# A change to a kernel

A Trainium2 kernel in raw Bass. Each change is traced through the code before it is run; then its result is given, and at the end why.

## The inputs

From the reference program:

~~~python
D_MODEL = 1024
BATCH = 1
SEQ = 512
DEPTH = 2
GRID_W = 64
CTX_LEN = 256
N_EVEN = (DEPTH + 1) // 2
N_ODD = DEPTH // 2
RNN_WIDTH = D_MODEL // 2
LRU_HEADS = 8
LRU_HEAD_DIM = RNN_WIDTH // LRU_HEADS
LRU_CONV = 4
LRU_C = 8.0
LRU_A_MIN = 0.9
LRU_A_MAX = 0.999
HYENA_WIDTH = D_MODEL // 2
HYENA_ORDER = 2
HYENA_SHORT_CONV = 3
FILTER_EMB = 33
FILTER_HIDDEN = 64
HYENA_DECAY_TARGET = 1e-2
HYENA_FAST_PCT = 0.3
HYENA_SLOW_PCT = 1.5
HYENA_SHIFT = 0.05
IN_WIDTH = 2 * RNN_WIDTH + (HYENA_ORDER + 1) * HYENA_WIDTH
CONF_KERNEL = 31
N_EXPERTS = 16
EC_CAPACITY = 2
EXPERT_FF = 1024
N_MOD = 6
EPS = 1e-6
DEPTH_2 = 1
N_MIXERS = 4
MIX_WIDTH = 256
HEAD_DIM = 64
N_HEADS = 4
NORM_EPS = 1e-6
NEG_INF = -1e30
GDN_CONV = 4
GDN_CHUNK = 64
SG_CHUNK = 128
SG_GROUPS = 4
SG_GROUP_DIM = MIX_WIDTH // SG_GROUPS
RWKV_DECAY_RANK = 64
RWKV_A_RANK = 64
RWKV_GN_EPS = 64e-5
RW_WIDTH = 3 * MIX_WIDTH + RWKV_DECAY_RANK + RWKV_A_RANK
NSA_KV_DIM = HEAD_DIM
NSA_CMP_LEN = 32
NSA_SEL_BLOCK = 64
def setup_inputs(seed=0):
    out = dict(first_inputs(seed))
    for name, value in second_inputs(seed + 1).items():
        if name != "x":
            out[name + "_2"] = value
    return out
def setup_inputs(seed=0):
    import zlib
    import numpy as np
    out = dict(_drawn_inputs(seed))
    spreads = {}
    factors = {'conv_a_b': 2.772,
     'lru_br': 51.932,
     'lru_bi': 27.395,
     'conv_b_b': 6.671,
     'filt_freq': 2.904,
     'cf_b1': 8.0,
     'cf_dw_b': 7.293,
     'cf_ln_b': 8.0,
     'cf_b2': 8.0,
     'sg_ln_gain_2': 4.685,
     'sg_ln_bias_2': 32.819,
     'sg_b_s_2': 3.004,
     'rw_w_up_2': 3.293,
     'rw_a0_2': 5.545,
     'rw_k_k_2': 136.26,
     'rw_k_a_2': 3.283,
     'rw_gn_bias_2': 8.0,
     'nsa_cmp_pos_2': 4.99,
     'gdn_norm_2': 2.736,
     'rw_gn_gain_2': 2.978}
    for name, (base, spread) in spreads.items():
        noise = np.random.default_rng([zlib.crc32(name.encode()), seed]).standard_normal(out[name].shape)
        drawn = base * np.exp(spread * noise) if base else spread * noise
        out[name] = jnp.asarray(drawn.astype(out[name].dtype))
    for name, factor in factors.items():
        out[name] = (out[name] * factor).astype(out[name].dtype)
    return out
~~~

## The kernel

This version passes the check below. Parts that the changes do not touch are left out, as marked.

~~~python
import itertools
import math
import numpy as np
import concourse.bass as bass
from concourse import mybir
F32 = mybir.dt.float32
ALU = mybir.AluOpType
ACT = mybir.ActivationFunctionType
AXX = mybir.AxisListType.X
P = 128
T = 512
D = 1024
KD = D // P
NT = T // P
TC = 256
NE = 16
NPAIR = NE // 2
CAP = 2 * T // NE
FF = 1024
# ... lines 20 to 31 left out
NCMP = T // 16 - 1
SLOPES = [2.0 ** (-8.0 * (h + 1) / 4) for h in range(4)]
NRING = 9
# ... lines 35 to 37 left out
HALVES = [slice(0, 64), slice(64, 128)]
# ... lines 39 to 63 left out
def shape_constants():
# ... lines 65 to 95 left out
    put("cdist", cd.reshape(P, -1))
# ... lines 97 to 109 left out
def dft_constants():
# ... lines 111 to 119 left out
    fwd = fwd.reshape(2, P, 2 * T).transpose(1, 0, 2).reshape(P, -1)
    inv = inv.reshape(2 * NT, P, half).transpose(1, 0, 2).reshape(P, -1)
# ... lines 122 to 124 left out
    folded = folded.reshape(2, P, 2 * T).transpose(1, 0, 2).reshape(P, -1)
# ... lines 126 to 133 left out
    win = win.reshape(NT, P, RW).transpose(1, 0, 2).reshape(P, -1)
    return [np.ascontiguousarray(a.astype(np.float32)) for a in (fwd, inv, folded, z.T, win)]
class Kernel:
    def __init__(self, nc, a, known):
        self.nc, self.a, self.known, self.counted = nc, a, known, {}
        self.sems, self.count = {}, {}
# ... lines 140 to 142 left out
        self.X = sb("residual", [P, KD, T])
        self.H = sb("normed", [P, KD, T])
# ... lines 145 to 147 left out
        self.MOD = sb("mods", [P, 2, 48, 2])
# ... lines 149 to 156 left out
        self.bank = [nc.alloc_psum_tensor(f"bank{i}", [P, 512], F32) for i in range(8)]
        self.base = -(-nc.sbuf_base // 32) * 32
    def sem(self, name):
        if name not in self.sems:
            self.sems[name] = self.nc.alloc_semaphore(name)
            self.count[name] = 0
        return self.sems[name]
    def up(self, sem, name=None, step=1):
        s = self.sem(sem)
        self.count[sem] += step
        if name is not None:
            assert name not in self.counted, name
            self.counted[name] = (sem, self.count[sem])
        return s, step
    def at(self, name):
        sem, value = self.known[name] if self.known else ("vector", 1)
        return self.sem(sem), value
    def vec(self, ins, name=None):
        ins.then_inc(*self.up("vector", name))
        self.nc.vector.wait_ge(self.sems["vector"], self.count["vector"])
    def act(self, ins, name=None):
        ins.then_inc(*self.up("scalar", name))
        self.nc.scalar.wait_ge(self.sems["scalar"], self.count["scalar"])
    def mm(self, out, lhsT, rhs, start=True, stop=True):
        return self.nc.tensor.matmul(out, lhsT, rhs, start=start, stop=stop, skip_group_check=True)
    def turn(self, out, in_, n=P):
        return self.nc.tensor.transpose(out, in_, self.con("ident", 0, n, 0, n))
# ... lines 184 to 189 stand in the diff
    def con(self, name, i=0, n=None, p0=0, p1=P):
        o = COFF[name] + i
        return self.C[p0:p1, o:o + (n if n is not None else dict(CONST)[name] - i)]
    def blocks(self, name, i):
# ... lines 194 to 222 left out
def most_of(filler):
    for n in itertools.count():
# ... lines 225 to 227 left out
def strips_tensor(k, name, c, kd, src, b):
    t = k.nc.tensor
    t.wait_ge(*k.at(f"{name}.sq{c}"))
    for g in range(4):
        ins = k.mm(k.bank[b][32 * g:32 * g + 32, 0:P], k.con("ones", 0, 32), src[:, g * P:(g + 1) * P], c == 0, c == kd - 1)
    ins.then_inc(*k.up("tensor", f"{name}.sum{c}"))
def square_scalar(k, name, c, dst, src, ready, scale=1.0):
    k.nc.scalar.wait_ge(*k.at(ready))
    k.act(k.nc.scalar.activation(dst, src, ACT.Square, scale=scale), f"{name}.sq{c}")
# ... lines 237 to 257 left out
def modulated_vector(k, name, norm, b, src, slot, dst):
    v = k.nc.vector
    v.wait_ge(*k.at(f"{norm}.spread"))
    for c in range(KD):
        k.vec(v.scalar_tensor_tensor(out=dst(c), in0=src(c), scalar=k.GA[:, slot, c:c + 1], in1=k.bank[b][:, :],
# ... lines 263 to 275 left out
        k.act(k.nc.scalar.activation(dst(c), dst(c), ACT.Identity, bias=shift(c)), f"{name}.shifted{c}")
def gain_vector(k, slot, norm, off, layer, scale_chunk, r=0):
    v = k.nc.vector
    k.vec(v.tensor_scalar(k.GA[:, slot, :], k.MOD[:, layer, scale_chunk:scale_chunk + 8, r], 1.0, None, ALU.add))
# ... lines 280 to 282 left out
def project_steps(k, name, sources, free=(None, None)):
    p = k.nc.sync
    for i, src in enumerate(sources):
        last = f"{name}.mm{i - 2}" if i >= 2 else free[i]
        if last:
            p.wait_ge(*k.at(last))
        p.dma_start(k.W[:, i % 2, :, :], src).then_inc(*k.up(f"w{i % 2}", f"{name}.w{i}", 16))
        yield
def project_tensor(k, name, n_chunks, rhs, n, behind=None, ready=None):
# ... lines 292 to 322 left out
def pairs_tensor(k, f, name, x, n_pairs, behind, ready=None):
    t = k.nc.tensor
    def product(dst, w, y, start=True):
# ... lines 326 to 380 left out
    def add(x, y, e, done=None):
# ... lines 382 to 407 left out
def dwconv_vector(k, dst, src, n, wname, w0, stride, ntap, lead, bname=None, b0=0, name=None):
    v, last = k.nc.vector, [j for j in range(ntap) if j != lead][-1]
# ... lines 410 to 434 left out
        k.vec(v.scalar_tensor_tensor(out=tmp3, in0=tmp3, scalar=1.0 / d, in1=tmp2, op0=ALU.add, op1=ALU.mult))
    k.vec(v.scalar_tensor_tensor(out=tmp, in0=tmp3, scalar=1.0, in1=tmp, op0=ALU.add, op1=ALU.mult))
    k.vec(v.tensor_scalar(x, x, 0.0, None, ALU.max))
    k.vec(v.scalar_tensor_tensor(out=x, in0=tmp, scalar=2.0, in1=x, op0=ALU.mult, op1=ALU.add), f"{name}.softplus")
# ... lines 439 to 443 left out
ROWS = [(layer, n) for layer in range(2) for n in range(24)]
NEARLY = 4 * KD
def adaln_sync(k, wm, lo, hi, free=()):
    p, slots = k.nc.sync, wm.shape[1]
    for n in range(lo, hi):
        layer, j = ROWS[n]
# ... lines 450 to 453 left out
        src = k.a["w_mod"][layer].rearrange("(k p) c -> k p c", p=P)[j % KD][:, (j // KD) * 2048:(j // KD + 1) * 2048]
        p.dma_start(wm[:, (n - lo) % slots, :], src).then_inc(*k.up(f"wm{lo}_{(n - lo) % slots}", f"ad.w{n}", 16))
# ... lines 456 to 476 left out
        ins = k.turn(k.bank[4 + g % 2][:, j * P:(j + 1) * P], rows[:, j * P:(j + 1) * P])
# ... lines 478 to 492 left out
def mods_vector(k, g):
    v, layer, i = k.nc.vector, g // 3, g % 3
# ... lines 495 to 507 left out
        self.both = at.sb("filt_both", [P, RW])
        self.hid = at.sb("hidden", [P, 2, T])
        self.back = at.sb("hidden_back", [P, T // 2])
# ... lines 511 to 517 left out
class Mixer:
    def __init__(self, k):
        at = Place(k.nc, k.base)
# ... lines 521 to 528 left out
        self.slot = lru.sb("lru_slots", [P, 2, 2, 3, T])
        more = lru.then()
# ... lines 531 to 551 left out
def data_loads(k, m):
# ... lines 553 to 555 left out
    s.dma_start(k.X[:, :, :], a["x_fm"].rearrange("p (k t) -> p k t", k=KD)).then_inc(*k.up("x_in", "x.in", 16))
    s.dma_start(f.folded[:, :, :], a["folded"].rearrange("p (k t) -> p k t", k=2)).then_inc(*k.up("folded", "sp.folded", 16))
def filter_hidden_tensor(k, f, layer):
    t = k.nc.tensor
    t.wait_ge(*k.at(f"sp.w{layer + 1}"))
# ... lines 561 to 602 left out
def taps_tensor(k, f, o):
    t, bank = k.nc.tensor, k.bank
    for n in range(2):
        t.wait_ge(*k.at(f"sp.both{o}"))
        if n == 0 and o == 0:
            t.wait_ge(*k.at("sp.back"))
# ... lines 609 to 621 left out
    t, bank = k.nc.tensor, k.bank
# ... lines 623 to 646 left out
    k.vec(v.scalar_tensor_tensor(out=dst, in0=q, scalar=-c1, in1=dst, op0=ALU.mult, op1=ALU.add))
    k.vec(v.scalar_tensor_tensor(out=dst, in0=q, scalar=-(2 * math.pi - c1), in1=dst, op0=ALU.mult, op1=ALU.add))
    k.vec(v.tensor_scalar(dst, dst, 3.1415925, -3.1415925, ALU.min, ALU.max), name)
def opening_vector(k, m, f):
    v, bank, SPL = k.nc.vector, k.bank, k.SPL
# ... lines 652 to 700 left out
    v, bank, q, parts = k.nc.vector, k.bank, f.q, f.parts
# ... lines 702 to 719 left out
    k.vec(k.nc.vector.scalar_tensor_tensor(out=dst, in0=src, scalar=k.GA[:, slot, c:c + 1], in1=r, op0=ALU.mult, op1=ALU.mult),
          f"{name}.scaled{c}")
# ... lines 722 to 776 left out
def block_tensor(k, n, b, last=None):
    t = k.nc.tensor
    t.wait_ge(*k.at(f"in{n}.w"))
    if last:
        t.wait_ge(*k.at(last))
    for c in range(KD):
        ins = k.mm(k.bank[b][:, :], k.W[:, n % 2, c, :], k.H[:, c, :], c == 0, c == KD - 1)
# ... lines 784 to 790 left out
        ins = k.mm(k.bank[6][:, 0:TC], k.W[:, n % 2, c, :], m.xc[:, c, :], c == 0, c == KD - 1)
# ... lines 792 to 798 left out
    t, bank = k.nc.tensor, k.bank
# ... lines 800 to 807 left out
    s, bank = k.nc.scalar, k.bank
# ... lines 809 to 827 left out
    k.vec(v.scalar_tensor_tensor(out=s, in0=a, scalar=1.0, in1=s, op0=ALU.add, op1=ALU.mult))
    k.vec(v.scalar_tensor_tensor(out=h, in0=a, scalar=1.0, in1=h, op0=ALU.add, op1=ALU.mult))
# ... lines 830 to 847 left out
    t, bank = k.nc.tensor, k.bank
# ... lines 849 to 862 left out
    t, bank = k.nc.tensor, k.bank
# ... lines 864 to 874 left out
    v, bank, kf, sd = k.nc.vector, k.bank, m.kf, m.sd
# ... lines 876 to 887 left out
def hyena_back_tensor(k, m, o):
    t, bank = k.nc.tensor, k.bank
    t.wait_ge(*k.at("hy.idft"))
    t.wait_ge(*k.at(f"hy{o}.product{NT - 1}"))
    for c in range(KR):
# ... lines 893 to 896 left out
        ins.then_inc(*k.up("tensor", f"hy{o}.back{c}"))
def hyena_out_vector(k, m, o, c):
    v, z, b = k.nc.vector, m.pr[:, 8 + c, :], k.bank[c]
    front, back = z[:, 0:T // 2], z[:, T - 1:T // 2 - 1:-1]
    bias = k.vector_of("filt_bias", 4 * o + c)
    v.wait_ge(*k.at(f"hy{o}.back{c}"))
    k.vec(v.scalar_tensor_tensor(out=front, in0=front, scalar=bias, in1=b[:, 0:TC], op0=ALU.mult, op1=ALU.add))
    k.vec(v.scalar_tensor_tensor(out=back, in0=back, scalar=bias, in1=b[:, 0:TC], op0=ALU.mult, op1=ALU.add))
# ... lines 905 to 923 left out
        ins = k.mm(k.bank[4 + i % 4][:, :], out_weights(k, m, i % 3)[:, c, :], m.pr[:, 4 + c, :], c == 0, c == KD - 1)
# ... lines 925 to 948 left out
        k.vec(v.scalar_tensor_tensor(out=k.X[:, i, :], in0=k.bank[4 + i % 4][:, :], scalar=k.MOD[:, 0, 16 + i, 0:1],
                                     in1=k.X[:, i, :], op0=ALU.mult, op1=ALU.add), f"wo.out{i}")
ROWS_BEHIND = (5, 7, 9, 11, 13, 14, 15)
ROWS_WITH = {7: 1, 9: 1, 11: 1, 13: 1, 15: 1, 16: 1, 17: 2, 18: 1}
def mixer0_sync(k, m, experts):
# ... lines 954 to 971 left out
    p.dma_start(k.C[:, NFIRST:], a["consts"][:, NFIRST:]).then_inc(*k.up("consts_more", "consts.more", 16))
# ... lines 973 to 978 left out
    p.dma_start(k.X[:, :, :], a["x_fm"].rearrange("p (k t) -> p k t", k=KD)).then_inc(*k.up("x_in", "x.again", 16))
    out_sync(k, m, experts)
def mixer0_tensor(k, m, experts):
    t = k.nc.tensor
    first = adaln_tensor(k, m.filters.wm, k.cs, 0, KD, k.mrow)
    second = adaln_tensor(k, m.filters.wm, k.cs, KD, 2 * KD, k.mrow)
# ... lines 985 to 1016 left out
    t.wait_ge(*k.at("consts.more"))
    fence(k, "layer0", "tensor")
def mixer0_vector(k, m, experts):
# ... lines 1020 to 1060 left out
    v.wait_ge(*k.at("consts.more"))
# ... lines 1062 to 1065 left out
def mixer0_scalar(k, m):
# ... lines 1067 to 1079 left out
    for c in range(KD):
        square_scalar(k, "e0.n", c, k.H[:, c, :], k.X[:, c, :], f"wo.out{c}")
    s.wait_ge(*k.at("consts.more"))
    fence(k, "layer0", "scalar")
NEARLIER = 4
class Experts:
    def __init__(self, k, layer):
        L, at = f"_{layer}", Place(k.nc, k.base)
        self.layer, self.name = layer, f"e{layer}"
        ring = at.sb("experts" + L, [P, NRING - 2, 4, FF])
# ... lines 1090 to 1096 left out
        self.pt, self.tok = k.R, k.mrow
# ... lines 1098 to 1100 left out
        self.yy = at.sb("y" + L, [P, D])
        self.pm0 = self.yy[:, 0:512].rearrange("p (n e c) -> p n e c", n=NT, e=2)
# ... lines 1103 to 1107 left out
        self.rg = (at if layer else top).sb("router_gain" + L, [P, KD + 1, 32])
        late = Place(k.nc, k.mixed)
        assert at.next <= late.next
        spare = late.sb("spare" + L, [P, 4, FF])
        self.hst = late.sb("hs_t" + L, [P, 2, 4, P])
        assert layer == 0 or late.next <= k.nc.sbuf_usable_end
        self.xs = k.W[:, 1, :, :]
        self.ring = [spare[:, :, :]] + [ring[:, n, :, :] for n in range(NRING - 2)]
# ... lines 1116 to 1134 stand in the diff
        c = slice(2 * h, 2 * h + 2)
        k.nc.sync.dma_start(dst[:, c, :], src[:, c, :]).then_inc(*k.up(f"half{h}{n % 2}", f"{m.name}.w{n}.{h}", 16))
def experts_sync(k, m, first):
    p, last = k.nc.sync, len(m.order)
    for n in range(first, last - 2):
        if n in m.halved:
            for h in range(2):
                p.wait_ge(*k.at(f"{m.name}.begun" if h == 0 else m.used(n - NRING)))
                unit_sync(k, m, n, h)
            continue
# ... lines 1145 to 1159 stand in the diff
    gain_vector(k, 2, "norm2_g", 8 * m.layer, m.layer, 32)
    k.vec(v.memset(m.rg[:, :, :], 0.0))
    k.vec(v.memset(m.rg[:, KD, NE:32], 1.0))
    v.wait_ge(*k.at(f"{m.name}.router"))
    shift = k.MOD[:, m.layer, 24:24 + KD, 0].unsqueeze(2).broadcast_to([P, KD, NE])
# ... lines 1165 to 1168 left out
def route_sums_tensor(k, m, c, squares):
# ... lines 1170 to 1173 left out
    for left, src in ((m.rg[:, c, :], k.X[:, c, :]), (m.rg[:, KD, :], squares)):
        for g in range(4):
            ins = k.mm(b[32 * g:32 * g + 32, 0:P], left, src[:, g * P:(g + 1) * P], c == 0 and src is not squares,
                       c == KD - 1 and src is squares)
    if c == 0:
        ins = k.mm(b[:, P:P + NE], k.con("ones"), m.sh[:, :], False, True)
    ins.then_inc(*k.up("tensor", f"{m.name}.n.sum{c}"))
def route_tensor(k, m):
    t, bank, name = k.nc.tensor, k.bank, m.name
# ... lines 1183 to 1187 left out
        ins = k.turn(bank[2][0:NE, n * P:(n + 1) * P], m.pb[:, n, :])
# ... lines 1189 to 1197 left out
def tokens_tensor(k, m, n):
    t = k.nc.tensor
    for h in range(2):
        if n >= 2:
            t.wait_ge(*k.at(f"{m.name}.ht{n - 2}.{h}"))
        for c in range(4):
            ins = k.turn(k.bank[4 + (2 * n + h) % 4][:, c * P:(c + 1) * P], k.X[:, 4 * h + c, n * P:(n + 1) * P])
        ins.then_inc(*k.up("tensor", f"{m.name}.h_tm{n}.{h}"))
def route_scalar(k, m):
    s, bank, name = k.nc.scalar, k.bank, m.name
# ... lines 1208 to 1212 left out
    for n in range(NT):
# ... lines 1214 to 1217 left out
        s.dma_start(k.a[f"rows{m.layer}"][n * P:(n + 1) * P, :], m.ht[:, n, :]).then_inc(*k.up(f"{name}.rows{n}", f"{name}.kept{n}", 16))
def route_vector(k, m):
    v, bank, name, SM = k.nc.vector, k.bank, m.name, k.SM
# ... lines 1221 to 1232 left out
    k.vec(v.memset(m.pt[:, :], 1.0))
# ... lines 1234 to 1244 left out
    k.vec(v.tensor_tensor_scan(wk[:, 0, :], m.pt[0:NE, :], wk[:, 1, :], 0.0, ALU.mult, ALU.add), f"{name}.ranks")
# ... lines 1246 to 1249 left out
def tell_vector(k, m):
    v = k.nc.vector
    k.vec(v.tensor_tensor_scan(m.tok[:, :], m.pt[:, :], m.pt[:, :], -1.0, ALU.mult, ALU.add))
# ... lines 1253 to 1260 left out
def places_tensor(k, m, i):
    t, b = k.nc.tensor, k.bank[7 if i else 5]
    t.wait_ge(*k.at(f"{m.name}.told" if i < 2 else f"{m.name}.pick{i}"))
    for n in range(NT):
        ins = k.mm(b[:, 0:NE + 1], picked(m, i)[:, n, :, :].rearrange("p e c -> p (e c)"), m.told[:, n, :], n == 0, n == NT - 1)
    ins.then_inc(*k.up("tensor", f"{m.name}.found{i}"))
def places_vector(k, m, i):
# ... lines 1268 to 1272 left out
    for e, r in enumerate(HALVES):
        k.vec(v.tensor_copy(g[r, 1:2], b[r, 2 * i + e:2 * i + e + 1]), f"{m.name}.gate{i}" if e else None)
def give_vector(k, m, i):
    g = m.gate[:, i % 2, :]
    k.vec(k.nc.vector.tensor_scalar(m.pt[:, :], m.tok[:, :], g[:, 0:1], g[:, 1:2], ALU.is_equal, ALU.mult), f"{m.name}.pt{i}")
def fetched(i):
    return i >= NPAIR - NFETCH
def rows_of(m, i):
    return m.ht[:, i - (NPAIR - NFETCH), :]
def rows_pool(k, m):
# ... lines 1283 to 1285 left out
    for i in range(NPAIR - NFETCH, NPAIR):
        g.wait_ge(*k.at(f"{m.name}.place{i}"))
        if i == NPAIR - NFETCH:
            g.wait_ge(*k.at(f"{m.name}.gather{i - 1}.1"))
        g.indirect_dma_start(rows_of(m, i), None, k.a[f"rows{m.layer}"], bass.IndirectOffsetOnAxis(m.place[:, 0:1], 0)).then_inc(
            *k.up(f"{m.name}.fetched{i}", f"{m.name}.xr{i}", 16))
def gather_tensor(k, m, i, h):
    t, b = k.nc.tensor, k.bank[6 + h]
    t.wait_ge(*k.at(f"{m.name}.gate{i}" if i else f"{m.name}.pick0"))
    if fetched(i):
        t.wait_ge(*k.at(f"{m.name}.xr{i}"))
    for c in range(4 * h, 4 * h + 4):
        dst = b[:, (c % 4) * P:(c % 4 + 1) * P]
        if fetched(i):
            ins = k.turn(dst, rows_of(m, i)[:, c * P:(c + 1) * P])
        else:
            for n in range(NT):
                ins = k.mm(dst, m.ht[:, n, c * P:(c + 1) * P], picked(m, i)[:, n, :, :], n == 0, n == NT - 1)
    ins.then_inc(*k.up("tensor", f"{m.name}.gather{i}.{h}"))
def gather_scalar(k, m, i, h):
    k.nc.scalar.wait_ge(*k.at(f"{m.name}.gather{i}.{h}"))
    for c in range(4 * h, 4 * h + 4):
# ... lines 1308 to 1328 stand in the diff
def up_vector(k, m, i, e):
    v = k.nc.vector
    v.wait_ge(*k.at(f"{m.name}.silu{i}.{e}"))
    k.vec(v.tensor_tensor(m.hs[:, e, :], m.hs[:, e, :], k.bank[3 - 2 * e][:, :], ALU.mult), f"{m.name}.hs{i}.{e}")
def hidden_tensor(k, m, i, e):
    t, bank = k.nc.tensor, k.bank
    t.wait_ge(*k.at(f"{m.name}.hs{i}.{e}"))
    for c in range(4):
        ins = k.turn(bank[2 + e][:, c * P:(c + 1) * P], m.hs[:, e, c * P:(c + 1) * P])
    ins.then_inc(*k.up("tensor", f"{m.name}.hidden{i}.{e}"))
# ... lines 1339 to 1389 stand in the diff
        if more:
            gather_tensor(k, m, i + 1, 0)
        hidden_tensor(k, m, i, 1)
        if i:
# ... lines 1394 to 1401 stand in the diff
    route_vector(k, m)
    pick_vector(k, m, 0)
    pick_vector(k, m, 1)
    tell_vector(k, m)
    for i in range(NPAIR):
        if i and i + 1 < NPAIR:
# ... lines 1408 to 1410 left out
        if i + 1 < NPAIR:
# ... lines 1412 to 1422 left out
    scatter_vector(k, m, NPAIR - 1)
    fence(k, m.name, "vector")
def experts_scalar(k, m, behind):
# ... lines 1426 to 1429 left out
    for i in range(NPAIR):
        up_scalar(k, m, i, 0)
        up_scalar(k, m, i, 1)
        hidden_scalar(k, m, i, 0)
        if i + 1 < NPAIR:
            gather_scalar(k, m, i + 1, 0)
# ... lines 1436 to 1446 stand in the diff
    def __init__(self, k):
        at = Place(k.nc, k.base)
        self.wm = at.sb("cf_wmod", [P, 14, 2048])
# ... lines 1450 to 1471 left out
def mixer1_tensor(k, m, experts):
    t, bank = k.nc.tensor, k.bank
    spread_tensor(k, "c0", 2)
    rows = adaln_tensor(k, m.wm, k.cs, NEARLY, len(ROWS), m.rows)
    def means(i):
        if i % 2 and i > 1:
            strips_tensor(k, "cm", i // 2 - 1, KD, m.y[:, i // 2 - 1, :], 3)
    project_tensor(k, "c1", 2 * KD, lambda c: k.H[:, c, :], T, means, "c0.shifted")
    for _ in range(KD):
        next(rows)
    strips_tensor(k, "cm", KD - 1, KD, m.y[:, KD - 1, :], 3)
# ... lines 1483 to 1485 left out
    for c in range(KD):
        strips_tensor(k, "cn", c, KD, k.H[:, c, :], 6)
# ... lines 1488 to 1500 left out
def mixer1_scalar(k, m):
    s = k.nc.scalar
    strips_scalar(k, "c0")
    modulate_scalar(k, "c0", lambda c: k.MOD[:, 1, c, 0:1], lambda c: k.H[:, c, :])
# ... lines 1505 to 1516 left out
    for i in range(1, KD // 2 + 1):
        if i < KD // 2:
            pair_scalar(k, m.fast, "c2", i)
        for c in (2 * i - 2, 2 * i - 1):
            square_scalar(k, "e1.n", c, m.y[:, c, :], k.X[:, c, :], f"c2.out{c}")
    fence(k, "layer1", "scalar")
def mixer1_vector(k, m, experts):
    v, bank, u, gs = k.nc.vector, k.bank, m.u, m.gs
    gain_vector(k, 0, "norm1_g", 8, 1, 8)
    strips_vector(k, "c0", KD, 3)
    modulated_vector(k, "c0", "c0", 2, lambda c: k.X[:, c, :], 0, lambda c: k.H[:, c, :])
# ... lines 1528 to 1570 left out
        at = Place(k.nc, k.base)
# ... lines 1572 to 1587 left out
        self.at, self.til, self.qt, self.aq, self.kh = (d.sb("delta_" + n, [P, 4, T]) for n in ("at", "til", "qt", "aq", "kh"))
        self.bv, self.aak, self.ark, self.vv, self.kv = (d.sb("delta_" + n, [P, 2, T]) for n in ("bv", "aak", "ark", "v", "kv"))
        self.lam = d.sb("delta_lam", [P, 4, NCH])
        self.z3, self.up = self.ys[:, 4, :], self.ys[:, 5, 0:256]
# ... lines 1592 to 1605 left out
        self.pt = n.sb("scores_t", [P, 2, 8 * P])
# ... lines 1607 to 1622 left out
    t, H = k.nc.tensor, k.H
    def product(dst, w, x, start=True):
# ... lines 1625 to 1680 left out
    v, H, ft, early = k.nc.vector, k.H, m.ft, early_vector(k, m)
# ... lines 1682 to 1733 left out
        k.vec(v.scalar_tensor_tensor(out=y, in0=lw, scalar=k.vector_of("rw_mu_2", c), in1=y, op0=ALU.mult, op1=ALU.add),
              f"rw.mixed{c}")
# ... lines 1736 to 1761 left out
ORDER = [NPROJ + 8 * q + m for m in range(KD) for q in range(4)]
# ... lines 1763 to 1765 left out
class Gates:
    def __init__(self, k, m):
        PJ = m.pj
# ... lines 1769 to 1798 left out
        ins = k.mm(b[:, :], w[:, c, :], k.H[:, c, :], c == 0, c == KD - 1)
# ... lines 1800 to 1804 left out
    t, H, a, b = k.nc.tensor, k.H, k.bank[3], k.bank[7]
    w0, w1 = g.w[i % 2][:, 0, :, :], g.w[i % 2][:, 1, :, :]
    def product(dst, w, x, start=True):
# ... lines 1808 to 1928 left out
    v, H, t = k.nc.vector, k.H, g.t
# ... lines 1930 to 1947 left out
def masked(k, dst, ps, mask, name=None):
# ... lines 1949 to 1951 left out
def head_sums_tensor(k, name, after, src, b):
    k.nc.tensor.wait_ge(*k.at(after))
    k.mm(k.bank[b][:, :], k.con("blk1"), src).then_inc(*k.up("tensor", name))
# ... lines 1955 to 1959 left out
        ins = k.mm(k.bank[b][32 * g:32 * g + 32, 0:P], m.heads[:, 32 * i:32 * i + 32], src[:, g * P:(g + 1) * P], i == 0, last)
# ... lines 1961 to 1977 left out
def head_square_scalar(k, name, after, dst, src, scale=1.0):
    k.nc.scalar.wait_ge(*k.at(after))
    k.act(k.nc.scalar.activation(dst, src, ACT.Square, scale=scale), name)
# ... lines 1981 to 1983 left out
    k.vec(v.scalar_tensor_tensor(out=x, in0=k.bank[b][:, :], scalar=-1.0 / HD, in1=x, op0=ALU.mult, op1=ALU.add),
          f"{name}.centred{i}")
# ... lines 1986 to 1988 left out
    k.vec(v.scalar_tensor_tensor(out=x, in0=x, scalar=gain, in1=k.bank[b][:, :], op0=ALU.mult, op1=ALU.mult), f"{name}.scaled{i}")
# ... lines 1990 to 1995 left out
def to_rows_tensor(k, name, b, src, dst=HALVES):
# ... lines 1997 to 2008 left out
    t, bank, PJ, SL = k.nc.tensor, k.bank, m.pj, m.sl
# ... lines 2010 to 2064 left out
def gdn_prepare_vector(k, m):
    v, bank, PJ, SL, SM = k.nc.vector, k.bank, m.pj, m.sl, k.SM
# ... lines 2067 to 2079 left out
    for p in range(2):
# ... lines 2081 to 2094 left out
        k.vec(v.scalar_tensor_tensor(out=m.til[:, p, :], in0=key, scalar=-1.0, in1=B, op0=ALU.mult, op1=ALU.mult))
# ... lines 2096 to 2101 left out
        v.wait_ge(*k.at(f"gp{p}.kk"))
        k.vec(v.tensor_tensor(E, bank[0][:, :], DD, ALU.mult))
        k.vec(v.scalar_tensor_tensor(out=E, in0=E, scalar=-1.0, in1=BB, op0=ALU.mult, op1=ALU.mult))
# ... lines 2105 to 2138 left out
def rwkv_prepare_tensor(k, m):
    t, bank, PJ = k.nc.tensor, k.bank, m.pj
    aa, kk, e = k.mrow[:, :], m.z3[:, :], k.R[:, :]
# ... lines 2142 to 2174 left out
    s, bank, PJ = k.nc.scalar, k.bank, m.pj
# ... lines 2176 to 2201 left out
def rwkv_prepare_vector(k, m):
    v, bank, PJ = k.nc.vector, k.bank, m.pj
    lw, L, aa, kk, e = PJ[:, 12, :], PJ[:, 13, :], k.mrow[:, :], m.z3[:, :], k.R[:, :]
# ... lines 2205 to 2293 left out
class Deltas:
    def __init__(self, k, m):
        PJ = m.pj
# ... lines 2297 to 2300 left out
def products_tensor(k, *products):
    last = {}
    for n in range(NCH):
        c = slice(n * CH, (n + 1) * CH)
        for name, b, left, right, change in products:
            for r, o in zip(HALVES, OTHERS if change else HALVES):
                last[name] = k.mm(k.bank[b][o, c], left[r, c], right[r, c])
            if n == NCH - 1:
                last[name].then_inc(*k.up("tensor", name))
# ... lines 2310 to 2521 left out
UNITS = [(n // 2, n % 2, 2 * (n % 3)) for n in range(2 * NT)]
# ... lines 2523 to 2563 left out
def keys_vector(k, m):
    v, bank, PJ = k.nc.vector, k.bank, m.pj
    KC, KS, KW = (PJ[:, NKV + i, :] for i in range(3))
# ... lines 2567 to 2575 left out
    for n in range(NT):
        b = bank[NBANKS[n]]
        k.vec(v.tensor_copy(m.vs[:, n, :, :], b[:, 0:256].rearrange("p (q c) -> p q c", q=2)[:, :, 64:128]))
        src = b[:, 320:332].rearrange("p (h b) -> p h b", b=3)
# ... lines 2580 to 2584 left out
    for h in range(2):
        src = KC[:, 16 * h:16 * h + 16 * NCMP].rearrange("p (n j) -> p j n", j=16)
# ... lines 2587 to 2643 left out
def attention_tensor(k, m, filler):
    last = len(UNITS) - 1
# ... lines 2646 to 2653 left out
    for n in range(1, last + 1):
        if n == last:
            k.nc.tensor.wait_ge(*k.at("mg.w0"))
            k.nc.tensor.wait_ge(*k.at(f"at{last}.biased1.2"))
# ... lines 2658 to 2702 left out
def attention_vector(k, m, filler):
    last = len(UNITS) - 1
# ... lines 2705 to 2726 left out
def turned_weights_scalar(k, m, n):
# ... lines 2728 to 2730 left out
    for e in range(2):
        bb, pt = (k.bank[4 + 2 * e], k.bank[5 + 2 * e]), m.pt[:, e, :]
# ... lines 2733 to 2788 left out
def second_sync(k, m):
# ... lines 2790 to 2795 left out
    last = f"gates.mm{len(ORDER) - 1}"
# ... lines 2797 to 2829 left out
def second_scalar(k, m):
# ... lines 2831 to 2854 left out
    for i in range(KD // 2):
        if i:
            pair_scalar(k, m.fast, "w3", i)
            for c in (2 * i - 2, 2 * i - 1):
                square_scalar(k, "n3", c, k.H[:, c, :], k.X[:, c, :], f"w3.out{c}")
    for c in (KD - 2, KD - 1):
        square_scalar(k, "n3", c, k.H[:, c, :], k.X[:, c, :], f"w3.out{c}")
# ... lines 2862 to 2872 left out
def two_sums_tensor(k, e, c):
    t = k.nc.tensor
    t.wait_ge(*k.at(f"n1.sq{c}"))
    for g in range(4):
        ins = k.mm(k.bank[3][32 * g:32 * g + 32, 0:P], e.rg[:, c, :], k.H[:, c, g * P:(g + 1) * P], c == 0, c == KD - 1)
    ins.then_inc(*k.up("tensor", f"n1.sum{c}"))
def two_norms_vector(k):
# ... lines 2880 to 2887 left out
    for c in range(KD):
        k.vec(v.scalar_tensor_tensor(out=k.H[:, c, :], in0=k.X[:, c, :], scalar=k.GA[:, 3, c:c + 1], in1=bank[5][:, :],
                                     op0=ALU.mult, op1=ALU.mult), f"n2.out{c}")
def small_vector(k, m):
# ... lines 2892 to 2895 left out
    for c in range(KD):
        k.vec(v.scalar_tensor_tensor(out=k.X[:, c, :], in0=k.X[:, c, :], scalar=k.vector_of("final_g", c), in1=bank[4][:, :],
                                     op0=ALU.mult, op1=ALU.mult))
def second_vector(k, m):
# ... lines 2900 to 2926 left out
    for c in range(KD):
        k.vec(v.scalar_tensor_tensor(out=k.X[:, c, :], in0=k.X[:, c, :], scalar=k.vector_of("final_gain_2", c), in1=bank[2][:, :],
                                     op0=ALU.mult, op1=ALU.mult), f"n3.out{c}")
def build(nc, a, known):
    k = Kernel(nc, a, known)
    nc.sync.dma_start(k.V[:, :], a["vecs"]).then_inc(*k.up("vecs", "vecs", 16))
    mixer0, experts0, mixer1, experts1, second = Mixer(k), Experts(k, 0), Conformer(k), Experts(k, 1), Second(k)
    mixer0_vector(k, mixer0, experts0)
    experts_vector(k, experts0)
    mixer1_vector(k, mixer1, experts1)
    experts_vector(k, experts1, lambda: two_weights_vector(k, experts1))
    second_vector(k, second)
    mixer0_scalar(k, mixer0)
    experts_scalar(k, experts0, lambda c, ready: square_scalar(k, "c0", c, k.H[:, c, :], k.X[:, c, :], ready))
    mixer1_scalar(k, mixer1)
    experts_scalar(k, experts1, lambda c, ready: square_scalar(k, "n1", c, k.H[:, c, :], k.X[:, c, :], ready))
# ... lines 2943 to 2955 stand in the diff
        rows_pool(k, m)
    p, out = nc.sync, a["out"].rearrange("p (k t) -> p k t", k=KD)
    mixer0_sync(k, mixer0, experts0)
# ... lines 2959 to 2961 left out
    mixer1_sync(k, mixer1, experts1)
    fence(k, "layer1", "sync")
    experts_sync(k, experts1, 5)
    p.wait_ge(*k.at(f"{experts1.name}.slots"))
    p.dma_start(k.W[:, 0, :, 0:96], a["w_small"].rearrange("p (k c) -> p k c", c=96)).then_inc(*k.up("w0", "ws", 16))
    fence(k, experts1.name, "sync")
    second_sync(k, second)
    for c in range(KD):
        p.wait_ge(*k.at(f"n3.out{c}"))
        p.dma_start(out[:, c, :], k.X[:, c, :]).then_inc(*k.up("out", f"stored{c}", 16))
    p.wait_ge(*k.at(f"stored{KD - 1}"))
    return k.counted
def columns(x):
    return np.ascontiguousarray(x).reshape(-1, P).T
def weight_blocks(w):
    k, n = w.shape
    return np.ascontiguousarray(w.reshape(k // P, P, n // P, P).transpose(2, 1, 0, 3).reshape(n // P, P, -1))
def feature_major(x):
    t, d = x.shape
    return np.ascontiguousarray(x.T.reshape(d // P, P, t).transpose(1, 0, 2).reshape(P, -1))
def arrange(inp):
    A = {k: np.asarray(x) for k, x in inp.items()}
    vecs = np.zeros((P, NVEC), np.float32)
    for name, w in VEC:
        o = VOFF[name]
        if name in ("filt_freq0", "filt_freq1"):
            vecs[:FHID, o] = A["filt_freq"][0, int(name[-1])]
        elif name in ("filt_b1", "filt_b2"):
            vecs[:FHID, o] = A[name][0]
        elif name in ("gdn_a_log_2", "gdn_dt_bias_2"):
            vecs[:4, o] = A[name][0]
        elif name == "gdn_norm_2":
            vecs[:64, o] = A[name][0]
            vecs[64:, o] = A[name][0]
        else:
            vecs[:, o:o + w] = columns(A[name])
# ... lines 2998 to 3000 left out
    f["x_fm"] = feature_major(A["x"][0])
    f["ctx_fm"] = feature_major(A["ctx"][0])
    f["w_mod"] = A["w_mod"]
    f["w_in"] = weight_blocks(A["w_in"][0])
    lw = np.stack([A["lru_wr"][0], A["lru_wi"][0]], 2).reshape(2, 4, 2, 2, 64, 64)
    f["lru_w"] = np.ascontiguousarray(lw.transpose(2, 4, 0, 1, 3, 5).reshape(2, 64, 16, 64))
    f["filt_w1"], f["filt_w2"], f["filt_w3"], f["filt_b3"] = (A["filt_w1"][0], A["filt_w2"][0], A["filt_w3"][0],
                                                             A["filt_b3"][0:1])
# ... lines 3009 to 3015 stand in the diff
    f["w_in_2"] = weight_blocks(w2[:, cols])
    small = np.zeros((D, 96), np.float32)
    small[:, 0:4], small[:, 32:36], small[:, 64:76] = w2[:, 768:772], w2[:, 772:776], w2[:, 3592:3604]
    f["w_small"] = np.ascontiguousarray(small.reshape(KD, P, 96).transpose(1, 0, 2).reshape(P, -1))
    f["rw_up"] = np.concatenate([A["rw_w_up_2"][0], A["rw_a_up_2"][0]], 0)
    f["sg_w"] = np.ascontiguousarray(A["sg_w_s_2"][0].transpose(2, 0, 1).reshape(P, -1))
    f["sg_b"] = A["sg_b_s_2"][0].reshape(1, -1)
    f["cmp_w1"] = np.ascontiguousarray(A["nsa_cmp_w1_2"][0].reshape(2, 32, 64, 64).transpose(0, 2, 1, 3).reshape(P, -1))
    f["cmp_w2"] = A["nsa_cmp_w2_2"][0].reshape(P, 64)
    f["cmp_pos"] = np.ascontiguousarray(A["nsa_cmp_pos_2"][0].transpose(0, 2, 1).reshape(P, 32))
    f["w_branch"] = weight_blocks(A["w_branch_2"][0].reshape(D, D))
    return {k: np.ascontiguousarray(x) for k, x in f.items()}
def program(make, shapes):
    known, nc = {}, None
    for _ in range(2):
# ... lines 3031 to 3033 left out
        for layer in range(2):
            a[f"rows{layer}"] = nc.dram_tensor(f"token_rows{layer}", (T, D), F32, kind="Internal").ap()
        a["out"] = nc.dram_tensor("out_0", (P, KD * T), F32, kind="ExternalOutput").ap()
        counted = build(nc, a, known)
        assert not known or known == counted
        known = counted
    return nc
def kernel(**inputs):
# ... lines 3042 to 3046 left out
    out = r.results[0]["out_0"].reshape(P, KD, T)
    return np.ascontiguousarray(out.transpose(2, 1, 0).reshape(1, T, D))
~~~

## The check

Each version is built for the chip and then run in the instruction-level simulator with its race detector on. The run must end, and the outputs must be finite and agree with the reference within bounds. A version can fail by a data race, a semaphore race, a deadlock, NaN or inf, wrong values, a read of memory that it has not written, or a refusal by the build. The simulator fills memory that was never written with NaN and refuses most reads of bytes that still belong to an earlier tile.

## Change 1, to the kernel above

~~~diff
--- before.py
+++ after.py
@@ -184,6 +184,8 @@
     def here(self, name, engine):
         self.sem(engine)
         self.counted[f"{name}.{engine}"] = (engine, self.count[engine])
+    def here_as(self, name, sem):
+        self.counted[name] = (sem, self.count[sem])
     def vector_of(self, name, i=0, n=1, parts=P):
         o = VOFF[name] + i
         return self.V[0:parts, o:o + n]
@@ -1116,19 +1118,23 @@
         self.ring += [k.H[:, :, :].rearrange("p (k c) t -> p k (c t)", k=4)]
         self.hs = k.SQ
         up = [(i, q, e, j) for i in range(NPAIR) for e in range(2) for j in range(2) for q in (1, 3)]
-        down = [(i, 2, e, j) for i in range(NPAIR) for j in range(2) for e in range(2)]
+        down = [(i, 2, f, j) for i in range(NPAIR) for f in range(2) for j in range(2)]
         self.order = sorted(up + down, key=lambda x: x[0])
         self.unit = {x: n for n, x in enumerate(self.order)}
         self.halved = (NRING, len(self.order) - 2, len(self.order) - 1)
     def used(self, n):
         i, q, e, j = self.order[n]
-        return f"{self.name}.down{i}.{j}" if q == 2 else f"{self.name}.up{i}.{e}.{j}.{q}"
+        return f"{self.name}.down{i}.{e}.{j}" if q == 2 else f"{self.name}.up{i}.{e}.{j}.{q}"
 def router_sync(k, m):
     k.nc.sync.dma_start(m.rt[:, :, :], k.a["router"][m.layer].rearrange("p (k e) -> p k e", k=KD)).then_inc(
         *k.up("router", f"{m.name}.router", 16))
 def unit_sync(k, m, n, h=None):
     i, q, e, j = m.order[n]
-    src, dst = k.a[f"exp_w{q}"][m.layer].rearrange("e j p (k f) -> e j p k f", k=4)[2 * i + e, j], m.ring[n % NRING]
+    dst = m.ring[n % NRING]
+    if q == 2:
+        src = k.a["exp_w2"][m.layer].rearrange("i f j p (k c) -> i f j p k c", k=4)[i, e, j]
+    else:
+        src = k.a[f"exp_w{q}"][m.layer].rearrange("e j p (k f) -> e j p k f", k=4)[2 * i + e, j]
     if h is None:
         k.nc.sync.dma_start(dst, src).then_inc(*k.up(f"ring{n % NRING}", f"{m.name}.w{n}", 16))
     else:
@@ -1145,15 +1151,16 @@
         if n >= NRING:
             p.wait_ge(*k.at(m.used(n - NRING)))
         unit_sync(k, m, n)
-    p.wait_ge(*k.at(m.used(last - 1 - NRING)))
     for h in range(2):
         for n in (last - 2, last - 1):
+            if h == 0:
+                p.wait_ge(*k.at(m.used(n - NRING)))
             unit_sync(k, m, n, h)
-def landed(k, m, n, c):
+def landed(k, m, n, halves=range(2)):
     if n in m.halved:
-        if c % 2 == 0:
-            k.nc.tensor.wait_ge(*k.at(f"{m.name}.w{n}.{c // 2}"))
-    elif c == 0:
+        for h in halves:
+            k.nc.tensor.wait_ge(*k.at(f"{m.name}.w{n}.{h}"))
+    else:
         k.nc.tensor.wait_ge(*k.at(f"{m.name}.w{n}"))
 def router_vector(k, m):
     v = k.nc.vector
@@ -1308,21 +1315,23 @@
         k.act(k.nc.scalar.activation(m.xs[:, c, :], k.bank[6 + h][:, (c % 4) * P:(c % 4 + 1) * P], ACT.Identity,
                                      bias=k.MOD[:, m.layer, 24 + c, 0:1], scale=k.GA[:, 2, c:c + 1]),
               f"{m.name}.xs{i}.{h}" if c % 4 == 3 else None)
-def up_tensor(k, m, i, e):
+def up_tensor(k, m, i, e, between=None):
     t = k.nc.tensor
     for j in range(2):
         if e == 0:
             t.wait_ge(*k.at(f"{m.name}.xs{i}.{j}"))
         for q, w in ((0, 1), (1, 3)):
             n = m.unit[i, w, e, j]
+            landed(k, m, n)
             for c in range(4):
-                landed(k, m, n, c)
                 for f in range(2):
                     ins = k.mm(k.bank[2 - 2 * e + q][HALVES[f], :], m.xs[:, 4 * j + c, 64 * e:64 * e + 64],
                                m.ring[n % NRING][:, c, 512 * f:512 * f + 512], j + c == 0, j == 1 and c == 3)
                 if n == 0 and c == 1:
                     ins.then_inc(*k.up("tensor", f"{m.name}.begun"))
             ins.then_inc(*k.up("tensor", m.used(n)))
+            if between and j == q == 0:
+                between()
 def up_scalar(k, m, i, e):
     k.nc.scalar.wait_ge(*k.at(m.used(m.unit[i, 3, e, 1])))
     k.act(k.nc.scalar.activation(m.hs[:, e, :], k.bank[2 - 2 * e][:, :], ACT.Silu), f"{m.name}.silu{i}.{e}")
@@ -1339,51 +1348,67 @@
 def hidden_scalar(k, m, i, e):
     k.nc.scalar.wait_ge(*k.at(f"{m.name}.hidden{i}.{e}"))
     k.act(k.nc.scalar.copy(m.hst[:, e, :, :], fm3(k.bank[2 + e][:, :], 4)), f"{m.name}.hst{i}.{e}")
-def scatter_tensor(k, m, i, chunks=range(KD), behind=None):
-    t = k.nc.tensor
-    t.wait_ge(*k.at(f"{m.name}.yy{i}.1"))
+def scatter_bank(k, i, c):
+    return k.bank[4 + c % (4 if i == NPAIR - 1 else 2)]
+def scatter_tensor(k, m, i, chunks=range(KD)):
+    t, back = k.nc.tensor, 4 if i == NPAIR - 1 else 2
     t.wait_ge(*k.at(f"{m.name}.pt{i}"))
     for c in chunks:
-        if c >= 2:
-            t.wait_ge(*k.at(f"{m.name}.add{i}.{c - 2}"))
-        k.mm(k.bank[4 + c % 2][:, :], m.yy[:, c * P:(c + 1) * P], m.pt[:, :]).then_inc(*k.up("tensor", f"{m.name}.scatter{i}.{c}"))
-        if behind:
-            behind(c)
+        t.wait_ge(*k.at(f"{m.name}.yy{i}.{c}"))
+        if c >= back:
+            t.wait_ge(*k.at(f"{m.name}.add{i}.{c - back}"))
+        k.mm(scatter_bank(k, i, c)[:, :], m.yy[:, c * P:(c + 1) * P], m.pt[:, :]).then_inc(
+            *k.up("tensor", f"{m.name}.scatter{i}.{c}"))
 def scatter_vector(k, m, i, chunks=range(KD)):
     v = k.nc.vector
     for c in chunks:
         v.wait_ge(*k.at(f"{m.name}.scatter{i}.{c}"))
-        k.vec(v.scalar_tensor_tensor(out=k.X[:, c, :], in0=k.bank[4 + c % 2][:, :], scalar=k.MOD[:, m.layer, 40 + c, 0:1],
+        k.vec(v.scalar_tensor_tensor(out=k.X[:, c, :], in0=scatter_bank(k, i, c)[:, :], scalar=k.MOD[:, m.layer, 40 + c, 0:1],
                                      in1=k.X[:, c, :], op0=ALU.mult, op1=ALU.add), f"{m.name}.add{i}.{c}")
-def down_tensor(k, m, i):
-    t = k.nc.tensor
-    t.wait_ge(*k.at(f"{m.name}.hst{i}.1"))
-    for j in range(2):
-        slot = [m.unit[i, 2, e, j] for e in range(2)]
-        for c in range(4):
-            for e in range(2):
-                landed(k, m, slot[e], c)
-            kk = 4 * j + c
-            for f in range(2):
-                for e in range(2):
-                    ins = k.mm(k.bank[f][HALVES[e], :], m.hst[:, e, kk % 4, 64 * (kk // 4):64 * (kk // 4) + 64],
-                               m.ring[slot[e] % NRING][:, c, 512 * f:512 * f + 512], kk == 0, kk == 7)
-        ins.then_inc(*k.up("tensor", f"{m.name}.down{i}.{j}"))
+def down_weights(m, n):
+    return m.ring[n % NRING].rearrange("p k c -> p (k c)").rearrange("p (g c e t) -> p g c e t", g=2, c=4, e=2)
+def down_tensor(k, m, i, f, j):
+    n = m.unit[i, 2, f, j]
+    w = down_weights(m, n)
+    landed(k, m, n)
+    for c in range(4):
+        for e in range(2):
+            ins = k.mm(k.bank[f][HALVES[e], :].rearrange("p (g t) -> p g t", g=2), m.hst[:, e, c, 64 * j:64 * j + 64],
+                       w[:, :, c, e, :], j + c == 0, j == 1 and c == 3)
+    ins.then_inc(*k.up("tensor", m.used(n)))
+def down_part_tensor(k, m, i, f, j, g):
+    n = m.unit[i, 2, f, j]
+    w = down_weights(m, n)
+    landed(k, m, n, (g,))
+    for c in range(4):
+        for e in range(2):
+            ins = k.mm(k.bank[f][HALVES[e], 256 * g:256 * g + 256], m.hst[:, e, c, 64 * j:64 * j + 64],
+                       w[:, g, c, e, :], j + c == 0, j == 1 and c == 3)
+    ins.then_inc(*k.up("tensor", f"{m.name}.down{i}.{f}.{j}.{g}"))
+def down_scalar(k, m, i, f):
+    k.nc.scalar.wait_ge(*k.at(f"{m.name}.down{i}.{f}.1"))
+    k.act(k.nc.scalar.copy(m.yy[:, 512 * f:512 * f + 512], k.bank[f][:, :]))
+    for c in range(4 * f, 4 * f + 4):
+        k.here_as(f"{m.name}.yy{i}.{c}", "scalar")
+def down_part_scalar(k, m, i, f, g):
+    o = 512 * f + 256 * g
+    k.nc.scalar.wait_ge(*k.at(f"{m.name}.down{i}.{f}.1.{g}"))
+    k.act(k.nc.scalar.copy(m.yy[:, o:o + 256], k.bank[f][:, 256 * g:256 * g + 256]))
+    for c in range(o // P, o // P + 2):
+        k.here_as(f"{m.name}.yy{i}.{c}", "scalar")
 def experts_tensor(k, m, behind):
     t, bank = k.nc.tensor, k.bank
     route_tensor(k, m)
     gather_tensor(k, m, 0, 0)
-    gather_tensor(k, m, 0, 1)
+    places_tensor(k, m, 0)
     for i in range(NPAIR):
         more = i + 1 < NPAIR
-        up_tensor(k, m, i, 0)
+        up_tensor(k, m, i, 0, None if i else lambda: gather_tensor(k, m, 0, 1))
         if more:
             places_tensor(k, m, i + 1)
         if i:
             scatter_tensor(k, m, i - 1, range(4))
         up_tensor(k, m, i, 1)
-        if i == 0:
-            places_tensor(k, m, 0)
         hidden_tensor(k, m, i, 0)
         if i:
             scatter_tensor(k, m, i - 1, range(4, 6))
@@ -1394,8 +1419,25 @@
             scatter_tensor(k, m, i - 1, range(6, KD))
         if more:
             gather_tensor(k, m, i + 1, 1)
-        down_tensor(k, m, i)
-    scatter_tensor(k, m, NPAIR - 1, behind=behind)
+        t.wait_ge(*k.at(f"{m.name}.hst{i}.1"))
+        for f in range(2 if more else 1):
+            for j in range(2):
+                down_tensor(k, m, i, f, j)
+    down_part_tensor(k, m, i, 1, 0, 0)
+    scatter_tensor(k, m, i, range(4))
+    down_part_tensor(k, m, i, 1, 1, 0)
+    behind(0)
+    behind(1)
+    down_part_tensor(k, m, i, 1, 0, 1)
+    scatter_tensor(k, m, i, range(4, 6))
+    behind(2)
+    behind(3)
+    down_part_tensor(k, m, i, 1, 1, 1)
+    behind(4)
+    behind(5)
+    scatter_tensor(k, m, i, range(6, KD))
+    behind(6)
+    behind(7)
     fence(k, m.name, "tensor")
 def experts_vector(k, m, ahead=None):
     v = k.nc.vector
@@ -1436,11 +1478,14 @@
         hidden_scalar(k, m, i, 1)
         if i + 1 < NPAIR:
             gather_scalar(k, m, i + 1, 1)
-        s.wait_ge(*k.at(f"{m.name}.down{i}.1"))
-        for f in range(2):
-            k.act(s.copy(m.yy[:, 512 * f:512 * f + 512], k.bank[f][:, :]), f"{m.name}.yy{i}.{f}")
+        if i + 1 < NPAIR:
+            down_scalar(k, m, i, 0)
+            down_scalar(k, m, i, 1)
     root_table_scalar(k)
+    down_scalar(k, m, i, 0)
     for c in range(KD):
+        if c in (2, 4):
+            down_part_scalar(k, m, i, 1, c // 2 - 1)
         behind(c, f"{m.name}.add{NPAIR - 1}.{c}")
     fence(k, m.name, "scalar")
 class Conformer:
@@ -2943,13 +2988,11 @@
     second_scalar(k, second)
     mixer0_tensor(k, mixer0, experts0)
     def first_sums(c):
-        for i in (c - 2,) if 2 <= c < KD - 1 else (KD - 3, KD - 2, KD - 1) if c == KD - 1 else ():
-            strips_tensor(k, "c0", i, KD, k.H[:, i, :], 3)
+        strips_tensor(k, "c0", c, KD, k.H[:, c, :], 3)
     experts_tensor(k, experts0, first_sums)
     mixer1_tensor(k, mixer1, experts1)
     def both_sums(c):
-        for i in (c - 2,) if 2 <= c < KD - 1 else (KD - 3, KD - 2, KD - 1) if c == KD - 1 else ():
-            two_sums_tensor(k, experts1, i)
+        two_sums_tensor(k, experts1, c)
     experts_tensor(k, experts1, both_sums)
     second_tensor(k, second)
     for m in (experts0, experts1):
@@ -3009,7 +3052,9 @@
     for n in ("w_out", "cf_w1", "cf_w2", "w_out_2"):
         f[n] = weight_blocks(A[n][0])
     f["router"] = np.ascontiguousarray(A["router"].reshape(2, KD, P, NE).transpose(0, 2, 1, 3).reshape(2, P, -1))
-    for n in ("exp_w1", "exp_w3", "exp_w2"):
+    f["exp_w2"] = A["exp_w2"].reshape(2, NPAIR, 2, 2, 4, P, 2, 2, 256).transpose(0, 1, 6, 3, 5, 7, 4, 2, 8).reshape(
+        2, NPAIR, 2, 2, P, 4 * FF)
+    for n in ("exp_w1", "exp_w3"):
         f[n] = A[n].reshape(2, NE, 2, 4, P, FF).transpose(0, 1, 2, 4, 3, 5).reshape(2, NE, 2, P, 4 * FF)
     w2 = A["w_in_2"][0]
     cols = np.r_[0:768, 776:3592, 3604:7956]
~~~

### Trace

1. The diff, in order.
- `here_as` records a name at the current count of a semaphore.
- `down` becomes (i, 2, f, j); `used` gives `down{i}.{f}.{j}`; `unit_sync` reads `exp_w2` through a six-axis view.
- The last two units get their own waits; `landed` waits once per unit, or on chosen halves.
- `up_tensor` gains `between`.
- Scatter waits per `yy{i}.{c}` and uses banks 4-7 for the last pair, 4-5 otherwise.
- `down_tensor` works per (f, j) in bank f. `down_part_tensor` and `down_part_scalar` split bank 1 into columns 0:256 and 256:512.
- `experts_tensor` and `experts_scalar` get a new order and tail. `first_sums` and `both_sums` run strip c directly.
- The host layout of `exp_w2` changes.

2. Host layout. `reshape(2, NPAIR, 2, 2, 4, P, 2, 2, 256)` splits rows as e, j, c, p and columns as f, g, t. The transpose gives i, f, j, p, g, c, e, t, and g·c·e·t = 2·4·2·256 = 4096 = 4·FF. `down_weights` reads g, c, e, t in that order. Row 512j + 128c + p meets `hst[:, e, c, 64 * j:64 * j + 64]`, the old indexing with kk = 4j + c. Values agree.

3. Ring. Each pair has 8 up and 4 down units, 96 in all, and `halved` is (9, 94, 95). Unit 9 is (0,2,0,1), slot 0. Its first half waits on `begun`, after c = 1 of unit 0, and its second on `used(0)`. Units 94 and 95 are (7,2,1,0) and (7,2,1,1), the two that the part products read, in slots 4 and 5. They wait on used(85) and used(86), both up units of pair 7. Half h covers flat elements 2048h to 2048h+2047, exactly slice g = h. The new names match on both sides.

4. Does `between` cause a clash or a cycle? PE runs gather 0.0 into bank 6, places 0 into bank 5, then up unit 0 into bank 2, then gather 0.1 into bank 7. For j = 1 it waits on `xs0.1`, so the scalar read of bank 7 ends before `places_tensor(1)` writes it. `told` comes from vector work ahead of its pair loop. The lines that first load unit 0 are left out. Nothing printed makes a cycle.

5. `yy` and `hst` reuse. `down_scalar(i, 0)` writes `yy` after `down{i}.0.1`. PE issued scatter i−1 chunks 6 and 7 earlier, and the Trainium skill (TensorE) states that MATMULs start and complete in program order, so those reads are over. `hst` of pair i+1 is written after the scalar has passed `down{i}.1.1`. `pm0` is read last by gather 0.1, before the first `yy` write. All three close.

6. Can up(i+1, 1) write bank 1 while `down_scalar(i, 1)` reads it? The old scatter waited on `yy{i}.1`, after both copies. Now `scatter_tensor(k, m, i - 1, range(4))` waits only for the f = 0 copy. It also waits on `add{i-1}.0` and `.1`. If vector runs `up_vector(i, 0)` before those adds, then `silu{i}.0`, which follows both copies on scalar, orders them. The order in the vector loop is left out, so this place stays undecided and carries no verdict.

7. Tail, waits. PE issues part (0,0), scatter 0-3, part (1,0), behind 0 and 1, part (0,1), scatter 4-5, behind 2 and 3, part (1,1), behind 4 and 5, scatter 6-7, behind 6 and 7. Scalar runs down f=0, sq0, sq1, part copy g=0, sq2, sq3, part copy g=1, sq4 onwards. Copy g=0 needs `down7.1.1.0`, issued before behind(0). Copy g=1 needs `down7.1.1.1`, issued before behind(4). sq2 and sq3 need adds 2 and 3, whose scatters are already issued. No cycle. H is slot 8, last used by unit 89, an up unit, so the squares may overwrite it.

8. Tail, accumulation. Does the g = 1 start damage g = 0? `j + c == 0` at part (0,1) clears the bits of all of bank 1. Columns 0:256 already finished with part (1,0), and the clear touches bits, not data. Between the start and end of each half no other start hits bank 1, because the scatters are in banks 4-7 and the strips in bank 3. Sums are right.

9. Tail, simultaneous access to bank 1. The scalar read is `k.act(k.nc.scalar.copy(m.yy[:, o:o + 256], k.bank[f][:, 256 * g:256 * g + 256]))` with f = 1, g = 0: bank 1, bytes 0-1023, all partitions. It comes directly after sq1. PE's `down_part_tensor(k, m, i, 1, 0, 1)` writes bank 1, bytes 1024-2047, in both halves of the partitions. What stands in front of it? `behind(1)` waits on sq1, the scalar instruction just before the copy. Then `landed(k, m, n, (g,))` waits on `w94.1`, a DMA ordered only by sync. The first wait covering the copy is `yy7.4`, in `scatter_tensor(k, m, i, range(4, 6))`, which comes after the part product.

10. Timing of that pair. sq1 releases both sides. Scalar's wait on `down7.1.1.0` is already met, so its 256-column copy starts at once. PE does four short strip matmuls and, if the weights have landed, eight 256-column matmuls into bank 1. They are likely to overlap, and no semaphore prevents it. The Trainium skill (PSUM) says a TensorE write and a ScalarE read of one bank × quadrant collide even at disjoint columns, raise `PSUM_COLLISION`, and can return wrong read data. The split by columns gives no protection.

11. The same pattern for g = 1: copy g = 1 reads bytes 1024-2047 after `down7.1.1.1`, and PE has no later bank 1 write before the fence. Only the first half is exposed. It recurs in both layers.

12. Weighing. Layout, ring, names and the wait graph hold. The place in step 6 rests on unseen order. Step 9 is an unordered write and read of PSUM bank 1 on printed lines, first met in layer 0's last pair. The forecast is a data race in the form of a bank conflict; the remaining doubt is whether disjoint columns of one bank get flagged.

Verdict before the run: it fails with a data race (chance of passing: 30 in 100).

### Result

The version failed with a data race.

~~~text
PsumBankConflict: PSUM bank conflict (core 0): Activation READ(bank1) and the earlier PE WRITE(bank1) both use PSUM bank 1, partitions 0-31, and nothing orders them: the earlier instruction is PE instruction #1873 and engine Activation is only synchronized with PE instructions through #1862.
Prior Instruction I-8891 :  PE Matmult out=[dt.float32@bank1_set+256:[[512, 64], [1, 256]]] in=[dt.float32@experts_0_75_set+14848:[[28672, 128], [1, 256]], dt.float32@hs_t_0_90_set+128:[[1024, 128], [1, 64]]] start_tensor_calc=False stop_tensor_calc=False tile_size=(128, 64) tile_position=(0, 0) 
Current Instruction I-5083 : ACT TensorCopy wait:S[tensor]>=350 out=[dt.float32@y_0_83_set+512:[[1024, 128], [1, 256]]] in=[dt.float32@bank1_set:[[512, 128], [1, 256]]]  update:S[scalar]++1
~~~

## Trying a fix

Step 9 found this: ACT's copy to `y_0_83_set+512` is half 0, and PE #1873 at `bank1_set+256` belongs to part (0,1), eleven instructions past #1862: eight strip matmuls, then its third product. Half 1 needs another bank; bank 0 is already copied out when `behind(1)` has waited.

~~~diff
--- before.py
+++ after.py
@@ -1383,5 +1383,5 @@
     for c in range(4):
         for e in range(2):
-            ins = k.mm(k.bank[f][HALVES[e], 256 * g:256 * g + 256], m.hst[:, e, c, 64 * j:64 * j + 64],
+            ins = k.mm(k.bank[f - g][HALVES[e], 256 * g:256 * g + 256], m.hst[:, e, c, 64 * j:64 * j + 64],
                        w[:, g, c, e, :], j + c == 0, j == 1 and c == 3)
     ins.then_inc(*k.up("tensor", f"{m.name}.down{i}.{f}.{j}.{g}"))
@@ -1394,5 +1394,5 @@
     o = 512 * f + 256 * g
     k.nc.scalar.wait_ge(*k.at(f"{m.name}.down{i}.{f}.1.{g}"))
-    k.act(k.nc.scalar.copy(m.yy[:, o:o + 256], k.bank[f][:, 256 * g:256 * g + 256]))
+    k.act(k.nc.scalar.copy(m.yy[:, o:o + 256], k.bank[f - g][:, 256 * g:256 * g + 256]))
     for c in range(o // P, o // P + 2):
         k.here_as(f"{m.name}.yy{i}.{c}", "scalar")
~~~

With f = 1, half 0 stays in bank 1 and half 1 moves to bank 0, so the first copy meets no PE write. Scatter 0-3 waits on `yy7.0`, after bank 0 was copied. Both users change together, columns stay the same, and no wait or count changes. Remaining risks are the unseen vector order of step 6, users of bank 0 behind the fence, and later faults that the stop hid. A pass is likely. Chance of passing: 85 in 100.

The patched version passed the check.

The pass confirms that moving half 1 to bank 0 cures the conflict in both layers, in the simulator; the patched version was not run on a chip. No wait was added, so the copy of half 0 may still overlap the products of half 1, and nothing of the change is given up. Writer and reader moved together and neither hunk was tested alone. The vector order of step 6 stays unseen.

## Why change 1 failed

The deciding rule is in the message and on the Trainium skill's PSUM page: a TensorE write and a ScalarE read of one bank × quadrant must be ordered, disjoint columns included. On a chip an overlap raises `PSUM_COLLISION` and can corrupt `yy`, so harm is real (not run). The kernel before the change copied only after `down{i}.1`, with no later PE write to bank 1 in the tail.

The trace in hindsight. The forecast was right, by the real cause, and step 9 decided it. Step 10 names the rule but says too much with "already met": `sq1` does not depend on `down7.1.1.0`, so that wait is only likely to be met by then. The missing order does not rest on it. The result settles the doubt in step 12: disjoint columns of one bank do get flagged. Step 6 rested on the left-out order of the vector loop; the patched version keeps those lines unchanged, and its run raised nothing there, which clears it for the simulator only. Step 4 left the first load of unit 0 open, and the pass shows no deadlock there.

To carry over. When a change splits one PSUM bank's result into column parts so that the copy of one part can overlap the products of the next, look for a wait that orders each copy against the next write to the same bank and quadrants, whichever columns it touches, or put the parts in different banks.
